# A change to a kernel

A Trainium2 kernel in raw Bass. Each change is traced through the code before it is run; then its result is given, and at the end why.

## The inputs

From the reference program:

~~~python
D_MODEL = 2048
BATCH = 1
SEQ = 256
DEPTH = 1
CHUNK = 64
Q_BLOCK = 128
N_MIXERS = 3
RMS_EPS = 1e-6
SB_HEADS = 16
SB_HEAD_DIM = D_MODEL // SB_HEADS
HG_HEADS = 16
HG_KEY_DIM = D_MODEL // HG_HEADS
HG_VAL_DIM = D_MODEL // HG_HEADS
HG_WIDTH = HG_HEADS * HG_KEY_DIM
MLA_HEADS = 16
MLA_NOPE = 128
MLA_ROPE = 64
MLA_V = 128
MLA_Q_RANK = 768
MLA_KV_RANK = 512
ROPE_THETA = 10000.0
D_FF = 4 * D_MODEL
LEFT_CHUNKS = 8
BAND = LEFT_CHUNKS + 1
MIX_WIDTH = D_MODEL
ATTN_WIDTH = MIX_WIDTH // 2
POOL_WIDTH = MIX_WIDTH - ATTN_WIDTH
HEAD_DIM = 128
N_HEADS = ATTN_WIDTH // HEAD_DIM
REL_CLIP = 128
POOL_WINDOWS = (2, 4, 8, 16)
N_POOL_GROUPS = len(POOL_WINDOWS)
POOL_GROUP = POOL_WIDTH // N_POOL_GROUPS
IN_WIDTH = 3 * ATTN_WIDTH + POOL_WIDTH
D_FF_2 = 5632
CONV_WIDTH = 3
NORM_EPS = 1e-6
_drawn_inputs = setup_inputs
def setup_inputs(seed=0):
    out = dict(first_inputs(seed))
    for name, value in second_inputs(seed + 1).items():
        if name != "x":
            out[name + "_2"] = value
    return out
def setup_inputs(seed=0):
    import zlib
    import numpy as np
    out = dict(_drawn_inputs(seed))
    spreads = {}
    factors = {'norm_mix': 3.372,
     'norm_mlp': 2.848,
     'pre_mix_g_2': 3.315,
     'rel_bias_2': 4.647,
     'pool_scale_2': 3.78,
     'post_mix_g_2': 3.456,
     'pre_ffn_g_2': 3.311,
     'conv_b_2': 6.974,
     'post_ffn_g_2': 4.804}
    for name, (base, spread) in spreads.items():
        noise = np.random.default_rng([zlib.crc32(name.encode()), seed]).standard_normal(out[name].shape)
        drawn = base * np.exp(spread * noise) if base else spread * noise
        out[name] = __import__('jax').numpy.asarray(drawn.astype(out[name].dtype))
    for name, factor in factors.items():
        out[name] = (out[name] * factor).astype(out[name].dtype)
    return out
~~~

## The kernel

This version passes the check below. Parts that the changes do not touch are left out, as marked.

~~~python
import concourse.bass as bass
from concourse import mybir
from contextlib import ExitStack
F32 = mybir.dt.float32
F32R = mybir.dt.float32r
ALU = mybir.AluOpType
ACT = mybir.ActivationFunctionType
KT = 16
TOK = 256
STRIP = 512
NRAW = 6
NW = 5
# ... lines 13 to 15 left out
WINDOWS = (2, 4, 8, 16)
class Queue:
    def __init__(self, name, sem):
        self.name, self.sem, self.count, self.items, self.met = name, sem, 0, [], {}
    def waits(self, tokens):
        for sem, value in tokens:
            if self.met.get(sem.name, 0) < value:
                self.met[sem.name] = value
                self.items.append(lambda eng, s=sem, v=value: eng.wait_ge(s, v))
    def op(self, fn, *tokens):
        self.waits(tokens)
        self.count += 1
        self.items.append(lambda eng: fn(eng).then_inc(self.sem, 1))
        return (self.sem, self.count)
    def dma(self, out, in_, sem, total, *tokens):
        self.waits(tokens)
        self.items.append(lambda eng: eng.dma_start(out, in_).then_inc(sem, 16))
        return (sem, total)
# ... lines 34 to 36 left out
def build(nc, A, out):
    with ExitStack() as ctx:
        def sb(name, shape, dt=F32):
            return ctx.enter_context(nc.sbuf_tensor(name, shape, dt))
        def sem(name):
            return ctx.enter_context(nc.semaphore(name))
        xT = sb("xT", [128, KT, TOK])
        aHL = sb("aHL", [128, KT, 2 * TOK], F32R)
        QK = sb("QK", [128, 4096])
# ... lines 46 to 48 left out
        T0 = sb("T0", [128, 4, TOK])
        T1 = sb("T1", [128, 4, TOK])
        zs = sb("zs", [128, 1536])
        E = sb("E", [128, 1536])
# ... lines 53 to 55 left out
        gains = sb("gains", [128, 136])
        conv = sb("conv", [128, 4, 88])
        r_a = sb("r_a", [128, TOK])
        r_b = sb("r_b", [128, TOK])
        rcol = sb("rcol", [128, 2])
        small = sb("small", [128, 16])
        ic16 = sb("ic16", [128, 4, 16])
        ps = [ctx.enter_context(nc.psum_tensor(f"ps{i}", [128, 4, 512], F32)) for i in range(2)]
        def area(*specs):
            with ExitStack() as phase:
                return [phase.enter_context(nc.sbuf_tensor(n, sh, dt)) for n, sh, dt in specs]
# ... lines 67 to 71 left out
        A2, vb2, oHL2 = attention_area(2)
        hid2, = area(("hid2", [128, 24, 2 * TOK], F32R))
        xn = QK[:, :].rearrange("p (t n) -> p t n", t=2)
        qk = QK[:, :].rearrange("p (g w h q) -> p g w h q", g=2, w=2, h=4)
        mT = QK[:, :].rearrange("p (t q) -> p t q", t=KT)
        Bt = vb2[:, :].rearrange("p (h k) -> p h k", h=8)
        vbv = {n: v[:, :].rearrange("p (j t n) -> p j t n", j=2, t=2) for n, v in ((1, vb1), (2, vb2))}
        rawv = raw[:, :].rearrange("p (s n) -> p s n", s=NRAW)
        stage = raw[:, 0:4096].rearrange("p (t n) -> p t n", t=2)
        Z3 = zs[:, :].rearrange("p (h q) -> p h q", h=4)
        E3 = E[:, :].rearrange("p (h q) -> p h q", h=4)
        Z4 = zs[:, 0:1024].rearrange("p (t q) -> p t q", t=4)
        E4 = E[:, 0:1024].rearrange("p (t q) -> p t q", t=4)
        PE = Queue("pe", sem("s_pe"))
        AC = Queue("act", sem("s_act"))
        DV = Queue("dve", sem("s_dve"))
# ... lines 88 to 94 stand in the diff
        def tt(q, o, a, b, op, w=()):
            return q.op(lambda e: e.tensor_tensor(o, a, b, op), *w)
        def stt(o, a, s, b, op0, op1, w=()):
            return DV.op(lambda e: e.scalar_tensor_tensor(out=o, in0=a, scalar=s, in1=b, op0=op0, op1=op1), *w)
        def ts(o, a, s1, s2, op0, op1=None, w=()):
            if op1 is None:
                return DV.op(lambda e: e.tensor_scalar(o, a, s1, None, op0), *w)
            return DV.op(lambda e: e.tensor_scalar(o, a, s1, s2, op0, op1), *w)
        def mm(e, o, l, r, start, stop):
# ... lines 104 to 110 stand in the diff
            return now[0], free[f"set{now[0]}"]
        def side_set():
            return 1 - now[0], free[f"set{1 - now[0]}"]
        c_id0 = PO.op(lambda e: e.memset(ident[:, :], 0.0))
        c_tr0 = PO.op(lambda e: e.memset(tri[:, :], 1.0))
        c_one = PO.op(lambda e: e.memset(ones[:, :], 1.0))
        c_ident = PO.op(lambda e: e.affine_select(out=ident[:, :], in_=ident[:, :], compare_op=ALU.not_equal, fill=1.0,
                                                  base=0, pattern=[[-1, 128]], channel_multiplier=1), c_id0)
        c_tri = PO.op(lambda e: e.affine_select(out=tri[:, :], in_=tri[:, :], compare_op=ALU.is_ge, fill=0.0,
                                                base=0, pattern=[[-1, 128]], channel_multiplier=1), c_tr0)
# ... lines 121 to 127 stand in the diff
                     "post_ffn_g_2", "pool_scale_2"):
# ... lines 129 to 142 stand in the diff
            for j in range(4):
                r = tp(e, ps[s][:, 1, j * 88:(j + 1) * 88], vec[0:88, 1 + j, :], 88)
            return r
        k = PE.op(f, t_vec, c_ident)
        t_g = DV.op(lambda e, s=s: e.tensor_copy(gains[:, 0:120], ps[s][:, 0, 0:120]), k)
# ... lines 148 to 186 stand in the diff
            def f(e):
                for j in range(4):
                    r = mm(e, ps[s][:, 0, 0:TOK], ones[:, :], Z4[:, j, :], j == 0, j == 3)
                return r
            k = PE.op(f, *parts, *fr, c_one)
            mean, y, h = E4[:, 0, :], E4[:, 1, :], E4[:, 2, :]
            v = ts(mean, ps[s][:, 0, 0:TOK], 1.0 / 2048, EPS, ALU.mult, ALU.add, w=[k, *free["E"]])
            p = act(h, mean, ACT.Sqrt, w=[v, *free["E"]])
            p = DV.op(lambda e: e.reciprocal(y, h), p)
            a = tt(DV, h, y, y, ALU.mult, w=[p])
            a = tt(DV, h, h, mean, ALU.mult, w=[a])
            a = ts(h, h, -0.5, 1.5, ALU.mult, ALU.add, w=[a])
            a = tt(DV, dst[:, :], y, h, ALU.mult, w=[a, *w])
            free[f"set{s}"], free["E"], free["zs"] = [v], [a], [k]
            return a
        parts = [None] * 4
# ... lines 203 to 210 stand in the diff
                src = w[kp * 256:(kp + 1) * 256, col:col + STRIP].rearrange("(t p) n -> p t n", p=128)
                pieces.append(dict(src=src, shape=2, mov=mov, kt=2 * (kp - koff), tok=tok, kind=kind, first=n == 0,
# ... lines 213 to 220 stand in the diff
            a = act(T0[:, :, :], ps[s][:, :, TOK:2 * TOK], w=[k, *free["T0"]])
            b = tt(DV, dst, ps[s][:, :, 0:TOK], T0[:, :, :], ALU.add, w=[a, k, *w])
            free["T0"], free[f"set{s}"] = [b], [b]
            return b
        def add_to(dst, s, k, w=()):
            a = tt(DV, dst, dst, ps[s][:, :, TOK:2 * TOK], ALU.add, w=[k, *w])
            b = tt(DV, dst, dst, ps[s][:, :, 0:TOK], ALU.add, w=[a])
            free[f"set{s}"] = [b]
            return b
        def split_block(dst, src, w, wd=()):
            h = act(dst[:, :, 0:TOK], src, w=w)
            l = tt(DV, dst[:, :, TOK:2 * TOK], src, dst[:, :, 0:TOK].bitcast(F32), ALU.subtract, w=[h, *w, *wd])
            return [h, l]
        t_oHL = [None] * KT
        q_t, k_t, v_t, s_t, a_t = {}, {}, {}, {}, {}
        vfree, afree = {0: [], 1: []}, {0: [], 1: []}
        def evac_qk(which, g, scale, r, rtok):
            def f(s, k):
                b = common(s, k, w=free["T1"])
                c = stt(qk[:, g % 2, which, :, :], T1[:, :, :], scale, rows4(r), ALU.mult, ALU.mult,
                        w=[b, state[rtok], *free[f"qk{g % 2}"]])
                free["T1"] = [c]
                (k_t if which else q_t)[g] = c
            return f
        def evac_v(g, blk):
            def f(s, k):
                for t in range(2):
                    a = act(vbv[blk][:, g % 2, t, :], ps[s][:, t, :], w=[k, state["rcol"], *vfree[g % 2]],
                            scale=rcol[:, t:t + 1])
                free[f"set{s}"] = [a]
                v_t[g] = a
            return f
        def rcols(r, rtok):
            def f():
                s, w = side_set()
                def g(e):
                    for t in range(2):
                        x = tp(e, ps[s][:, 0, t * 128:(t + 1) * 128], r[:, t * 128:(t + 1) * 128])
                    return x
                k = PE.op(g, state[rtok], c_ident, *w)
                state["rcol"] = DV.op(lambda e: e.tensor_copy(rcol[:, :], ps[s][:, 0, 0:256:128]), k)
                free[f"set{s}"] = [state["rcol"]]
            return f
# ... lines 264 to 270 left out
            def f():
                s, w = side_set()
                q, kk = qk[:, g % 2, 0, :, :], qk[:, g % 2, 1, :, :]
                def m(e):
                    for h in range(4):
                        mm(e, ps[s][:, h, 0:256], kk[:, h, 0:128], q[:, h, :], True, True)
                        r = mm(e, ps[s][:, h, 256:384], kk[:, h, 128:256], q[:, h, 128:256], True, True)
                    return r
                k = PE.op(m, q_t[g], k_t[g], *w)
                free[f"qk{g % 2}"] = [k]
                z = act(Z3, ps[s][:, :, 0:384], w=[k, *free["zs"]])
                a = act(E3, ps[s][:, :, 0:384], ACT.Abs, w=[k, *free["E"]])
                free[f"set{s}"] = [a]
                a = act(E3, E3, ACT.Exp, w=[a], scale=-1.0)
                a = act(E3, E3, ACT.Ln, w=[a], bias=1.0)
                a = stt(E3, Z3, 0.0, E3, ALU.max, ALU.add, w=[a])
                s_t[g] = keep_past(E3, [a])
            return f
        def sb_weights(g):
            def f():
                s, w = side_set()
                dst = A1[:, g % 2, :, :]
                def m(e):
                    for h in range(4):
                        mm(e, ps[s][:, h, 0:256], tri[:, :], E3[:, h, 0:256], True, False)
                        mm(e, ps[s][:, h, 128:256], ones[:, :], E3[:, h, 256:384], False, True)
                        r = mm(e, ps[s][:, h, 256:384], tri[:, :], E3[:, h, 256:384], True, True)
                    return r
                k = PE.op(m, s_t[g], c_tri, c_one, *w)
                free["E"] = [k]
                d = tt(DV, dst, Z3, ps[s][:, :, 0:384], ALU.subtract, w=[k, *afree[g % 2]])
                free[f"set{s}"], free["zs"] = [d], [d]
                d = act(dst, dst, ACT.Exp, w=[d])
                a_t[g] = keep_past(dst, [d])
            return f
        def values(g, blk):
            def f():
                s, w = side_set()
                A_, v, oHL = (A1, vbv[1], oHL1) if blk == 1 else (A2, vbv[2], oHL2)
                def m(e):
                    for h in range(4):
                        c = slice(h * 128, (h + 1) * 128)
                        mm(e, ps[s][:, h, 0:256], v[:, g % 2, 0, c], A_[:, g % 2, h, 0:256], True, False)
                        r = mm(e, ps[s][:, h, 128:256], v[:, g % 2, 1, c], A_[:, g % 2, h, 256:384], False, True)
# ... lines 315 to 323 stand in the diff
        first = {}
        for g in range(4):
            for which, name in enumerate("qk"):
                first[name, g] = strip(w_qkv, which * 2048 + g * STRIP, ALL8, aHL, t_aHL,
                                       evac_qk(which, g, 1.0 if which else QSCALE, r_a, "r1"))
            first["v", g] = strip(w_qkv, 4096 + g * STRIP, ALL8, aHL, t_aHL, evac_v(g, 1), kind="N")
        first["o"] = len(pieces)
        def r_job(name, dst, then=None):
            def f():
                state[name] = rms(dst, parts)
# ... lines 334 to 341 stand in the diff
            after((first["q", g + 1] if g < 3 else first["o"]) + 2, values(g, 1))
        def evac_residual(s4, gain=None):
# ... lines 344 to 353 stand in the diff
        t_hid = [None] * 24
        def evac_relu(t0):
            def f(s, k):
                b = common(s, k, w=free["T1"])
                c = stt(T1[:, :, :], T1[:, :, :], 0.0, rows4(r_b), ALU.max, ALU.mult, w=[b, state["r2"]])
                d = act(T0[:, :, :], T1[:, :, :], ACT.Square, w=[c, *free["T0"]])
                t = split_block(hid1[:, t0:t0 + 4, :], T0[:, :, :], [d, k])
                free["T0"], free["T1"] = t, [d]
                t_hid[t0:t0 + 4] = [t] * 4
            return f
        def load_bias(s, k):
            src = bass.AP(tensor=A["rel_rows"].tensor, offset=1, ap=[[1, 128], [385, 8], [1, 256]])
# ... lines 366 to 369 left out
        def turn_bias():
# ... lines 371 to 374 left out
                return r
            k = PE.op(m, state["bias0"], state["flip"], *w)
            a = act(vb2[:, :], ps[s][:, :, :].rearrange("p b n -> p (b n)"), w=[k])
            free[f"set{s}"] = [a]
            state["bias"] = DV.op(lambda e: e.memset(Bt[0:64, :, 192:256], -1e30), a)
        w1, w2 = A["mlp_w1"][0], A["mlp_w2"][0]
        at = 0
        for c, n in enumerate((6, 5, 5)):
# ... lines 383 to 402 stand in the diff
        t_pool = [None] * 8
# ... lines 404 to 434 stand in the diff
                b = common(s, k, w=free["T1"])
                free["T1"] = []
                for m in range(4):
                    n = 4 * j + m
                    t_oHL[8 + n] = split_tile(oHL2[:, 8 + n, :], T1[:, m, :], G["pool"][:, n:n + 1], [b])
                    free["T1"] = free["T1"] + t_oHL[8 + n]
            return f
        w_in = A["w_in_2"][0]
        first2 = {}
        u0 = strip(w_in, 3072, ALL8, aHL, t_aHL, evac_pool(0))
        strip(w_in, 3072 + STRIP, ALL8, aHL, t_aHL, evac_pool(1))
        for g in range(2):
            first2["q", g] = strip(w_in, g * STRIP, ALL8, aHL, t_aHL, evac_qk(0, g, QSCALE, r_b, "r4"))
            if g == 0:
                for j in range(2):
                    src = A["pool_w_2"][0][2 * j:2 * j + 2].rearrange("g (t p) n -> p (g t) n", p=128)
                    pieces.append(dict(src=src, shape=4, mov=oHL2, kt=4 * j, tok=t_pool, kind="P", first=True, last=True,
                                       evac=evac_mix(j)))
# ... lines 453 to 463 stand in the diff
                s, w = side_set()
                q, kk = qk[:, g % 2, 0, :, :], qk[:, g % 2, 1, :, :]
                B4 = Bt[:, 4 * g:4 * g + 4, :]
                def m(e):
                    for h in range(4):
                        mm(e, ps[s][:, h, 0:128], q[:, h, 0:128], kk[:, h, 0:128], True, True)
                        r = mm(e, ps[s][:, h, 128:384], q[:, h, 128:256], kk[:, h, :], True, True)
                    return r
                k = PE.op(m, q_t[g], k_t[g], *w)
                free[f"qk{g % 2}"] = [k]
                b0 = tt(DV, Z3[:, :, 0:128], ps[s][:, :, 0:128], B4[:, :, 128:256], ALU.add, w=[k, state["bias"], *free["zs"]])
# ... lines 475 to 498 stand in the diff
                s, w = side_set()
                def m(e):
                    for h in range(4):
                        for b in range(3):
                            r = tp(e, ps[s][:, h, b * 128:(b + 1) * 128], Z3[:, h, b * 128:(b + 1) * 128])
                    return r
                k = PE.op(m, *s_t[g], c_ident, *w)
                free["zs"] = [k]
                a_t[g] = act(A2[:, g % 2, :, :], ps[s][:, :, 0:384], w=[k])
                free[f"set{s}"] = [a_t[g]]
            return f
        for g in range(2):
            after(first2["v", g] + 1, sm_scores(g))
            after(first2["v", g] + 6, sm_turn(g))
            after((first2["q", 1] if g == 0 else first2["o"]) + 2, values(g, 2))
        def evac_mixed(s4):
# ... lines 515 to 553 stand in the diff
                dst = mT[:, 4 * s4:4 * s4 + 4, :]
                if c == 0:
                    common(s, k, dst=dst, w=[k])
                    return
                b = add_to(dst, s, k)
                parts[s4] = squares(s4, dst, [b], DV if s4 == 3 else PO)
            return f
        wu, wd = A["w_up_2"][0], A["w_down_2"][0]
        at = 0
        for c, n in enumerate((6, 5)):
            for j in range(n):
# ... lines 565 to 571 stand in the diff
        N = len(pieces)
        t_load, t_hi, t_lo, t_pe = {}, {}, {}, {}
        def load(i):
            if i < N:
                p = pieces[i]
                dst = rawv[:, i % NRAW, :].rearrange("p (t n) -> p t n", t=p["shape"])
                w = [t_lo[i - NRAW]] if i >= NRAW else []
                t_load[i] = SP.dma(dst, p["src"], s_raw[i % NRAW], 16 * (i // NRAW + 1), *w)
        def split(i):
# ... lines 581 to 586 left out
        def products(i, s, p):
            wh, wl, mov = Wh[:, i % NW, :], Wl[:, i % NW, :], p["mov"]
            P, kt = ps[s], p["kt"]
            def f(e):
                if p["kind"] == "T":
                    for t in range(2):
                        x = mov[:, kt + t, :]
                        for m in range(4):
                            c = slice(t * 512 + m * 128, t * 512 + (m + 1) * 128)
                            end = p["last"] and t == 1
                            mm(e, P[:, m, :], wh[:, c], x, p["first"] and t == 0, False)
                            r = mm(e, P[:, m, 0:TOK], wl[:, c], x[:, 0:TOK], False, end)
                elif p["kind"] == "N":
                    for t in range(2):
                        c = slice(t * 512, (t + 1) * 512)
                        for q in range(2):
                            hi = mov[:, kt + t, q * 128:(q + 1) * 128]
                            lo = mov[:, kt + t, TOK + q * 128:TOK + (q + 1) * 128]
# ... lines 605 to 607 left out
                else:
                    for g in range(2):
                        for m in range(2):
                            for t in range(2):
# ... lines 612 to 614 left out
                                r = mm(e, P[:, 2 * g + m, 0:TOK], wl[:, c], x[:, 0:TOK], False, t == 1)
                return r
            n = p["shape"]
            w = [t_hi[i], t_lo[i]] + [t for j in range(kt, kt + n) for t in p["tok"][j]]
            return f, w
        for i in range(NRAW):
            load(i)
        first_tiles(0, 4)
# ... lines 623 to 631 stand in the diff
                cur, w = next_set()
            f, wp = products(i, cur, p)
# ... lines 634 to 640 stand in the diff
        for j in range(KT):
            t = stt(mT[:, j, :], mT[:, j, :], G["pffn"][:, j:j + 1], r_a[:, :], ALU.mult, ALU.mult, w=[state["r7"]])
            t_y.append(tt(DV, mT[:, j, :], mT[:, j, :], xT[:, j, :], ALU.add, w=[t]))
        n_out = 0
        for c in range(4):
            s = c % 2
            b0 = 2 * (c // 2)
            def f(e, c=c, s=s, b0=b0):
                for t in range(2):
                    for j in range(4):
                        r = tp(e, ps[s][:, b0 + t, j * 128:(j + 1) * 128], mT[:, 4 * c + j, t * 128:(t + 1) * 128])
                return r
# ... lines 653 to 657 left out
        SP.waits([(s_out, 16 * n_out)])
# ... lines 659 to 694 left out
~~~

## The check

Each version is built for the chip and then run in the instruction-level simulator with its race detector on. The run must end, and the outputs must be finite and agree with the reference within bounds. A version can fail by a data race, a semaphore race, a deadlock, NaN or inf, wrong values, a read of memory that it has not written, or a refusal by the build. The simulator fills memory that was never written with NaN and refuses most reads of bytes that still belong to an earlier tile.

## Change 1, to the kernel above

~~~diff
--- before.py
+++ after.py
@@ -88,7 +88,7 @@
         PO = Queue("pool", sem("s_pool"))
         SP = Queue("sp", None)
         s_raw = [sem(f"s_raw{i}") for i in range(NRAW)]
-        s_x = [sem("s_x0"), sem("s_x1")]
+        s_x = [sem(f"s_x{i}") for i in range(4)]
         s_vec, s_bt, s_out = sem("s_vec"), sem("s_bt"), sem("s_out")
         def act(o, i, f=ACT.Copy, w=(), **kw):
             return AC.op(lambda e: e.activation(o, i, f, **kw), *w)
@@ -104,7 +104,7 @@
             return e.matmul(o, l, r, start=start, stop=stop, skip_group_check=True)
         def rows4(r):
             return r[:, :].unsqueeze(1).broadcast_to([128, 4, TOK])
-        free = {n: [] for n in ("T0", "T1", "E", "zs", "set0", "set1", "aHL", "qk0", "qk1")}
+        free = {n: [] for n in ("T0", "T1", "E", "zs", "set0", "set1", "mT", "qk0", "qk1")}
         now = [0]
         def next_set():
             now[0] = 1 - now[0]
@@ -121,7 +121,8 @@
         V = T1[:, :, :].rearrange("p t q -> p (t q)")
         vec = V[:, 0:640].rearrange("p (j n) -> p j n", j=5)
         x_in = A["x"]
-        tx = [SP.dma(xn[:, t, :], x_in[0, t * 128:(t + 1) * 128, :], s_x[t], 16) for t in range(2)]
+        tx = [[SP.dma(xn[:, t, c * 1024:(c + 1) * 1024], x_in[0, t * 128:(t + 1) * 128, c * 1024:(c + 1) * 1024],
+                      s_x[2 * c + t], 16) for t in range(2)] for c in range(2)]
         row = 0
         vec_loads = 0
         for name in ("norm_mix", "norm_mlp", "final_norm", "pre_mix_g_2", "post_mix_g_2", "pre_ffn_g_2",
@@ -129,14 +130,32 @@
             a = A[name]
             src = a.rearrange("(t p) -> t p", p=128) if len(a.shape) == 1 else a.rearrange("o (t p) -> (o t) p", p=128)
             vec_loads += 1
-            AC.dma(vec[row:row + src.shape[0], 0, :], src, s_vec, 0)
+            SP.dma(vec[row:row + src.shape[0], 0, :], src, s_vec, 0)
             row += src.shape[0]
-        for j in range(3):
-            AC.dma(vec[0:88, 1 + j, :], A["conv_w_2"][0, j, :].rearrange("(t p) -> t p", p=128), s_vec, 0)
-        AC.dma(vec[0:88, 4, :], A["conv_b_2"].rearrange("o (t p) -> (o t) p", p=128), s_vec, 0)
-        t_vec = (s_vec, 16 * (vec_loads + 4))
+        SP.dma(vec[0:88, 1:4, :], A["conv_w_2"][0].rearrange("j (t p) -> t j p", p=128), s_vec, 0)
+        SP.dma(vec[0:88, 4, :], A["conv_b_2"].rearrange("o (t p) -> (o t) p", p=128), s_vec, 0)
+        t_vec = (s_vec, 16 * (vec_loads + 2))
         def tp(e, o, i, n=128):
             return e.transpose(o, i, ident[0:n, 0:n])
+        G = {n: gains[:, 16 * j:16 * j + 16] for j, n in enumerate(("mix", "mlp", "final", "pre2", "post2", "ffn", "pffn"))}
+        G["pool"], G["in2"] = gains[:, 112:120], gains[:, 120:136]
+        t_xT = [None] * KT
+        def turn_x(half):
+            s, w = next_set()
+            def f(e):
+                for j in range(8):
+                    for t in range(2):
+                        r = tp(e, ps[s][:, j // 2, (j % 2) * 256 + t * 128:(j % 2) * 256 + t * 128 + 128],
+                               xn[:, t, (half * 8 + j) * 128:(half * 8 + j + 1) * 128])
+                return r
+            k = PE.op(f, *w, *tx[half], c_ident)
+            for c in range(2):
+                a = half * 8 + 4 * c
+                t = DV.op(lambda e: e.tensor_copy(xT[:, a:a + 4, :].rearrange("p t q -> p (t q)"),
+                                                  ps[s][:, 2 * c:2 * c + 2, :].rearrange("p b n -> p (b n)")), k)
+                t_xT[a:a + 4] = [t] * 4
+            free[f"set{s}"] = [t]
+        turn_x(0)
         s, w = next_set()
         def f(e, s=s):
             tp(e, ps[s][:, 0, 0:120], vec[0:120, 0, :], 120)
@@ -148,39 +167,19 @@
         t_cv = DV.op(lambda e, s=s: e.tensor_copy(conv[:, :, :].rearrange("p j n -> p (j n)"), ps[s][:, 1, 0:352]), k)
         t_gG = DV.op(lambda e: e.tensor_tensor(gains[:, 120:136], gains[:, 32:48], gains[:, 48:64], ALU.mult), t_g)
         free[f"set{s}"], free["T1"] = [t_cv], [k]
-        G = {n: gains[:, 16 * j:16 * j + 16] for j, n in enumerate(("mix", "mlp", "final", "pre2", "post2", "ffn", "pffn"))}
-        G["pool"], G["in2"] = gains[:, 112:120], gains[:, 120:136]
-        for g, win in enumerate(WINDOWS):
-            DV.op(lambda e, g=g, win=win: e.memset(ic16[:, g, :], 1.0 / win))
-            t_ms = (DV.sem, DV.count)
-            for t in range(win - 1):
-                t_ic = DV.op(lambda e, g=g, t=t: e.memset(ic16[:, g, t:t + 1], 1.0 / (t + 1)), t_ms)
-        t_xT = [None] * KT
-        for half in range(2):
-            s, w = next_set()
-            def f(e, half=half, s=s):
-                for j in range(8):
-                    for t in range(2):
-                        r = tp(e, ps[s][:, j // 2, (j % 2) * 256 + t * 128:(j % 2) * 256 + t * 128 + 128],
-                               xn[:, t, (half * 8 + j) * 128:(half * 8 + j + 1) * 128])
-                return r
-            k = PE.op(f, *w, *tx, c_ident)
-            t = DV.op(lambda e, half=half, s=s: e.tensor_copy(
-                xT[:, half * 8:half * 8 + 8, :].rearrange("p t q -> p (t q)"), ps[s][:, :, :].rearrange("p b n -> p (b n)")), k)
-            free[f"set{s}"] = [t]
-            for j in range(8):
-                t_xT[half * 8 + j] = t
+        turn_x(1)
         t_aHL = [None] * KT
         def split_tile(dst, src, gain, w, wd=()):
             h = act(dst[:, 0:TOK], src, w=w, scale=gain)
             l = stt(dst[:, TOK:2 * TOK], src, gain, dst[:, 0:TOK].bitcast(F32), ALU.mult, ALU.subtract, w=[h, *w, *wd])
             return [h, l]
-        def squares(strip, src, w, q=None):
+        def squares(strip, src, w, q=None, odd=None):
             q = q or PO
-            a = act(E4, src, ACT.Square, w=[*w, *free["E"]])
-            b = tt(q, E4[:, 0:2, :], E4[:, 0:2, :], E4[:, 2:4, :], ALU.add, w=[a])
-            c = tt(q, Z4[:, strip, :], E4[:, 0, :], E4[:, 1, :], ALU.add, w=[b, *free["zs"]])
-            free["E"] = [c]
+            name, B = (odd or ("T1", T1)) if strip % 2 else ("E", E4)
+            a = act(B[:, :, :], src, ACT.Square, w=[*w, *free[name]])
+            b = tt(q, B[:, 0:2, :], B[:, 0:2, :], B[:, 2:4, :], ALU.add, w=[a])
+            c = tt(q, Z4[:, strip, :], B[:, 0, :], B[:, 1, :], ALU.add, w=[b, *free["zs"]])
+            free[name] = [c]
             return c
         def rms(dst, parts, w=()):
             s, fr = side_set()
@@ -203,8 +202,6 @@
         def first_tiles(a, b):
             for j in range(a, b):
                 t_aHL[j] = split_tile(aHL[:, j, :], xT[:, j, :], G["mix"][:, j:j + 1], [t_xT[j], t_g])
-                if j % 4 == 3:
-                    parts[j // 4] = squares(j // 4, xT[:, j - 3:j + 1, :], [t_xT[j]])
         pieces = []
         def strip(w, col, ks, mov, tok, evac, kind="T", koff=0):
             for n, kp in enumerate(ks):
@@ -213,8 +210,11 @@
                                    last=n == len(ks) - 1, evac=evac))
             return len(pieces) - len(ks)
         jobs = {}
+        place = [0]
         def after(i, job):
             jobs.setdefault(i, []).append(job)
+        def later(n, job):
+            after(place[0] + n, job)
         state = {}
         def common(s, k, dst=None, w=()):
             dst = T1[:, :, :] if dst is None else dst
@@ -315,9 +315,11 @@
                     return r
                 k = PE.op(m, v_t[g], a_t[g], *w)
                 vfree[g % 2], afree[g % 2] = [k], [k]
-                t = split_block(oHL[:, 4 * g:4 * g + 4, :], ps[s][:, :, 0:256], [k])
-                free[f"set{s}"] = t
-                t_oHL[4 * g:4 * g + 4] = [t] * 4
+                hi = act(oHL[:, 4 * g:4 * g + 4, 0:TOK], ps[s][:, :, 0:TOK], w=[k])
+                lo = tt(DV, oHL[:, 4 * g:4 * g + 4, TOK:2 * TOK], ps[s][:, :, 0:TOK],
+                        oHL[:, 4 * g:4 * g + 4, 0:TOK].bitcast(F32), ALU.subtract, w=[hi, k])
+                free[f"set{s}"] = [hi, lo]
+                t_oHL[4 * g:4 * g + 4] = [[hi, lo]] * 4
             return f
         ALL8 = list(range(8))
         w_qkv = A["sb_w_qkv"][0]
@@ -334,8 +336,12 @@
                 if then:
                     then()
             return f
-        after(2, r_job("r1", r_a))
-        after(4, rcols(r_a, "r1"))
+        for j in range(4):
+            def first_squares(j=j):
+                parts[j] = squares(j, xT[:, 4 * j:4 * j + 4, :], [t_xT[4 * j]])
+            after(j, first_squares)
+        after(5, r_job("r1", r_a))
+        after(first["k", 0] + 4, rcols(r_a, "r1"))
         for g in range(4):
             after(first["v", g] + 1, sb_scores(g))
             after(first["v", g] + 6, sb_weights(g))
@@ -344,10 +350,16 @@
             def f(s, k):
                 x4 = xT[:, 4 * s4:4 * s4 + 4, :]
                 b = add_to(x4, s, k)
-                if gain is not None:
-                    for j in range(4 * s4, 4 * s4 + 4):
+                if gain is None:
+                    return
+                def tiles(a):
+                    for j in (a, a + 1):
                         t_aHL[j] = split_tile(aHL[:, j, :], xT[:, j, :], G[gain][:, j:j + 1], [b, k])
+                def sums():
                     parts[s4] = squares(s4, x4, [b])
+                later(0 if s4 == 3 else 1, sums)
+                later(1, lambda: tiles(4 * s4))
+                later(2, lambda: tiles(4 * s4 + 2))
             return f
         for s4 in range(4):
             strip(A["sb_w_o"][0], s4 * STRIP, ALL8, oHL1, t_oHL, evac_residual(s4, "mlp"))
@@ -383,20 +395,21 @@
             for j in range(n):
                 i = strip(w1, (at + j) * STRIP, ALL8, aHL, t_aHL, evac_relu(4 * j))
                 if at + j == 0:
-                    after(i + 2, r_job("r2", r_b))
+                    after(i + 4, r_job("r2", r_b))
             for s4 in range(4):
                 ev = evac_residual(s4, "in2" if c == 2 else None)
                 if c == 2 and s4 == 3:
                     ev = (lambda ev: lambda s, k: (ev(s, k), load_bias(s, k)))(ev)
                 strip(w2, s4 * STRIP, list(range(2 * at, 2 * (at + n))), hid1, t_hid, ev, koff=2 * at)
             at += n
-        def norm_x(a, b):
+        def norm_x(q):
             def f():
-                for j in range(a, b):
+                for j in range(4 * q, 4 * q + 4):
                     t = stt(xT[:, j, :], xT[:, j, :], G["final"][:, j:j + 1], r_a[:, :], ALU.mult, ALU.mult,
                             w=[state["r3"], *t_aHL[j]])
-                    if j % 4 == 3:
-                        parts[j // 4] = squares(j // 4, xT[:, j - 3:j + 1, :], [t])
+                def sums():
+                    parts[q] = squares(q, xT[:, 4 * q:4 * q + 4, :], [t], odd=("mT", mT[:, 0:4, :]))
+                later(1, sums)
             return f
         def r12():
             state["r4"] = tt(DV, r_b[:, :], r_b[:, :], r_a[:, :], ALU.mult, w=[state["r4"]])
@@ -404,31 +417,38 @@
         def evac_pool(u):
             def f(s, k):
                 b = common(s, k, w=free["T1"])
-                un = E4
-                c = tt(PO, un, T1[:, :, :], rows4(r_b), ALU.mult, w=[b, state["r4"], *free["E"]])
-                bufs = [T1, T0]
-                w0, src, t = [c, *free["T0"]], un, 0
-                for i in range(2 * u + 2):
-                    sh = 1 << i
-                    a = 2 if i == 2 * u + 1 else 0
-                    dst = bufs[i % 2]
-                    x = tt(PO, dst[:, a:4, sh:TOK], src[:, a:4, sh:TOK], src[:, a:4, 0:TOK - sh], ALU.add, w=w0)
-                    y = PO.op(lambda e, dst=dst, src=src, a=a, sh=sh: e.tensor_copy(dst[:, a:4, 0:sh], src[:, a:4, 0:sh]), *w0)
-                    w0, src = [x, y], dst
-                last = []
-                for j in range(2):
-                    g = 2 * u + j
-                    tiles = slice(2 * j, 2 * j + 2)
-                    B = bufs[(2 * u + j) % 2]
-                    p = stt(B[:, tiles, 16:TOK], B[:, tiles, 16:TOK], 1.0 / WINDOWS[g], un[:, tiles, 16:TOK],
-                            ALU.mult, ALU.subtract, w=w0)
-                    q = tt(DV, B[:, tiles, 0:16], B[:, tiles, 0:16],
-                           ic16[:, g:g + 1, :].broadcast_to([128, 2, 16]), ALU.mult, w=w0)
-                    q = tt(DV, B[:, tiles, 0:16], B[:, tiles, 0:16], un[:, tiles, 0:16], ALU.subtract, w=[q])
-                    t = split_block(oHL2[:, 4 * u + 2 * j:4 * u + 2 * j + 2, :], B[:, tiles, :], [p, q])
-                    t_pool[4 * u + 2 * j:4 * u + 2 * j + 2] = [t] * 2
-                    last += [q, *t]
-                free["T0"], free["T1"], free["E"] = last, last, last
+                un, bufs = E4, [T1, T0]
+                def windows():
+                    c = tt(PO, un, T1[:, :, :], rows4(r_b), ALU.mult, w=[b, state["r4"], *free["E"]])
+                    w0, src = [c, *free["T0"]], un
+                    for i in range(2 * u + 2):
+                        sh = 1 << i
+                        a = 2 if i == 2 * u + 1 else 0
+                        dst = bufs[i % 2]
+                        x = tt(PO, dst[:, a:4, sh:TOK], src[:, a:4, sh:TOK], src[:, a:4, 0:TOK - sh], ALU.add, w=w0)
+                        y = PO.op(lambda e, dst=dst, src=src, a=a, sh=sh: e.tensor_copy(dst[:, a:4, 0:sh], src[:, a:4, 0:sh]), *w0)
+                        w0, src = [x, y], dst
+                    free["T0"], free["T1"], free["E"] = w0, w0, w0
+                    later(2 if u == 0 else 5, lambda: means(w0))
+                def means(w0):
+                    t = []
+                    for j in range(2):
+                        g = 2 * u + j
+                        tiles = slice(2 * j, 2 * j + 2)
+                        B = bufs[g % 2]
+                        p = stt(B[:, tiles, 16:TOK], B[:, tiles, 16:TOK], 1.0 / WINDOWS[g], un[:, tiles, 16:TOK],
+                                ALU.mult, ALU.subtract, w=w0)
+                        q = tt(DV, B[:, tiles, 0:16], B[:, tiles, 0:16],
+                               ic16[:, g:g + 1, :].broadcast_to([128, 2, 16]), ALU.mult, w=w0)
+                        t.append((p, tt(DV, B[:, tiles, 0:16], B[:, tiles, 0:16], un[:, tiles, 0:16], ALU.subtract, w=[q])))
+                    last = []
+                    for j in range(2):
+                        g = 2 * u + j
+                        h = split_block(oHL2[:, 2 * g:2 * g + 2, :], bufs[g % 2][:, 2 * j:2 * j + 2, :], t[j])
+                        t_pool[2 * g:2 * g + 2] = [h] * 2
+                        last += [*t[j], *h]
+                    free["T0"], free["T1"], free["E"] = last, last, last
+                later(5 if u == 0 else 0, windows)
             return f
         def evac_mix(j):
             def f(s, k):
@@ -453,11 +473,11 @@
             first2["k", g] = strip(w_in, 1024 + g * STRIP, ALL8, aHL, t_aHL, evac_qk(1, g, 1.0, r_b, "r4"))
             first2["v", g] = strip(w_in, 2048 + g * STRIP, ALL8, aHL, t_aHL, evac_v(g, 2), kind="N")
         first2["o"] = len(pieces)
-        after(u0 + 2, r_job("r3", r_a))
-        after(u0 + 3, norm_x(0, 8))
-        after(u0 + 4, norm_x(8, 16))
-        after(u0 + 6, r_job("r4", r_b, r12))
-        after(u0 + 10, turn_bias)
+        after(u0 + 3, r_job("r3", r_a))
+        for j in range(4):
+            after(u0 + 5 + j, norm_x(j))
+        after(u0 + 11, r_job("r4", r_b, r12))
+        after(first2["q", 0] + 5, turn_bias)
         after(first2["q", 0] + 2, rcols(r_b, "r4"))
         def sm_scores(g):
             def f():
@@ -475,24 +495,28 @@
                 b1 = tt(DV, Z3[:, :, 128:384], ps[s][:, :, 128:384], B4, ALU.add, w=[k])
                 free[f"set{s}"] = [b1]
                 state["bias_read"] = b1
-                parts_ = [(slice(0, 128), 0), (slice(128, 384), 4)]
-                t = []
-                for c, o in parts_:
-                    n = c.stop - c.start
-                    x = DV.op(lambda e, c=c, o=o: e.tensor_reduce(small[:, o:o + 4], Z3[:, :, c], mybir.AxisListType.X, ALU.max),
-                              b0, b1)
-                    t.append(tt(DV, Z3[:, :, c], Z3[:, :, c], small[:, o:o + 4].unsqueeze(2).broadcast_to([128, 4, n]),
-                                ALU.subtract, w=[x]))
-                e_ = act(Z3, Z3, ACT.Exp, w=t)
-                t = []
-                for c, o in parts_:
-                    n = c.stop - c.start
-                    x = DV.op(lambda e, c=c, o=o: e.tensor_reduce(small[:, 8 + o:12 + o], Z3[:, :, c], mybir.AxisListType.X, ALU.add),
-                              e_)
-                    x = DV.op(lambda e, o=o: e.reciprocal(small[:, o:o + 4], small[:, 8 + o:12 + o]), x)
-                    t.append(tt(DV, Z3[:, :, c], Z3[:, :, c], small[:, o:o + 4].unsqueeze(2).broadcast_to([128, 4, n]),
-                                ALU.mult, w=[x]))
-                s_t[g] = t
+                spans = [(slice(0, 128), 0), (slice(128, 384), 4)]
+                def each(op, o, x):
+                    t = []
+                    for (c, at), y in zip(spans, x):
+                        n = c.stop - c.start
+                        t.append(tt(DV, Z3[:, :, c], Z3[:, :, c], small[:, o + at:o + at + 4].unsqueeze(2).broadcast_to([128, 4, n]),
+                                    op, w=[y]))
+                    return t
+                def reduce(op, o, w):
+                    return [DV.op(lambda e, c=c, at=at: e.tensor_reduce(small[:, o + at:o + at + 4], Z3[:, :, c],
+                                                                        mybir.AxisListType.X, op), *w) for c, at in spans]
+                def less_max():
+                    t = each(ALU.subtract, 0, reduce(ALU.max, 0, [b0, b1]))
+                    later(1, lambda: exps(t))
+                def exps(t):
+                    x = act(Z3, Z3, ACT.Exp, w=t)
+                    later(1, lambda: over_sum(x))
+                def over_sum(x):
+                    x = reduce(ALU.add, 8, [x])
+                    x = DV.op(lambda e: e.reciprocal(small[:, 0:8], small[:, 8:16]), *x)
+                    s_t[g] = each(ALU.mult, 0, [x, x])
+                later(1, less_max)
             return f
         def sm_turn(g):
             def f():
@@ -515,39 +539,76 @@
             def f(s, k):
                 dst = mT[:, 4 * s4:4 * s4 + 4, :]
                 b = common(s, k, dst=dst, w=[k])
-                parts[s4] = squares(s4, dst, [b], DV if s4 == 3 else PO)
-                if s4 == 3:
-                    state["r5"] = rms(r_a, parts)
-                    for j in range(KT):
-                        t = stt(mT[:, j, :], mT[:, j, :], G["post2"][:, j:j + 1], r_a[:, :], ALU.mult, ALU.mult, w=[state["r5"]])
-                        t = tt(DV, xT[:, j, :], xT[:, j, :], mT[:, j, :], ALU.add, w=[t])
-                        t_aHL[j] = split_tile(aHL[:, j, :], xT[:, j, :], G["ffn"][:, j:j + 1], [t, k])
+                if s4 < 3:
+                    def sums():
+                        parts[s4] = squares(s4, dst, [b])
+                    later(1, sums)
+                    return
+                parts[s4] = squares(s4, dst, [b], DV)
+                state["r5"] = rms(r_a, parts)
+                def begin(a, n):
+                    t = [stt(mT[:, j, :], mT[:, j, :], G["post2"][:, j:j + 1], r_a[:, :], ALU.mult, ALU.mult, w=[state["r5"]])
+                         for j in range(a, a + n)]
+                    t = [tt(PO, xT[:, j, :], xT[:, j, :], mT[:, j, :], ALU.add, w=[t[j - a]]) for j in range(a, a + n)]
+                    return [(j, t[j - a], act(aHL[:, j, 0:TOK], xT[:, j, :], w=[t[j - a], k], scale=G["ffn"][:, j:j + 1]))
+                            for j in range(a, a + n)]
+                def end(begun):
+                    for j, t, h in begun:
+                        lo = stt(aHL[:, j, TOK:2 * TOK], xT[:, j, :], G["ffn"][:, j:j + 1], aHL[:, j, 0:TOK].bitcast(F32),
+                                 ALU.mult, ALU.subtract, w=[t, h])
+                        t_aHL[j] = [h, lo]
                         if j % 4 == 3:
-                            parts[j // 4] = squares(j // 4, xT[:, j - 3:j + 1, :], [t])
+                            def sums(j=j, t=t):
+                                parts[j // 4] = squares(j // 4, xT[:, j - 3:j + 1, :], [t])
+                            later(2, sums)
+                def step(a, begun):
+                    def g():
+                        end(begun)
+                        if a < KT:
+                            later(1, step(a + 2, begin(a, 2)))
+                    return g
+                end(begin(0, 4))
+                later(0, step(6, begin(4, 2)))
             return f
         for s4 in range(4):
             strip(A["w_o_2"][0], s4 * STRIP, [4, 5, 6, 7, 0, 1, 2, 3], oHL2, t_oHL, evac_mixed(s4))
         def evac_conv(j, which, t0):
             def f(s, k):
                 b = common(s, k, w=free["T1"])
-                u = tt(PO, T1[:, :, :], T1[:, :, :], rows4(r_b), ALU.mult, w=[b, state["r6"]])
-                C = E4 if which else Z4
-                wait = free["E" if which else "zs"]
-                for m in range(4):
-                    n = which * 44 + 4 * j + m
-                    c = AC.op(lambda e, m=m, n=n: e.activation(C[:, m, :], T1[:, m, :], ACT.Identity, scale=conv[:, 2, n:n + 1],
-                                                               bias=conv[:, 3, n:n + 1]), u, t_cv, *wait)
-                    c = stt(C[:, m, 1:TOK], T1[:, m, 0:TOK - 1], conv[:, 1, n:n + 1], C[:, m, 1:TOK], ALU.mult, ALU.add, w=[c, u])
-                    c = stt(C[:, m, 2:TOK], T1[:, m, 0:TOK - 2], conv[:, 0, n:n + 1], C[:, m, 2:TOK], ALU.mult, ALU.add, w=[c])
-                free["T1"] = [c]
-                if not which:
-                    state["gelu"] = act(Z4, Z4, ACT.Gelu_apprx_tanh, w=[c])
-                    return
-                g = tt(PO, E4, E4, Z4, ALU.mult, w=[c, state["gelu"]])
-                free["zs"] = [g]
-                t = split_block(hid2[:, t0:t0 + 4, :], E4, [g, k])
-                free["E"] = t
-                t_hid[t0:t0 + 4] = [t] * 4
+                C, name = (E4, "E") if which else (Z4, "zs")
+                n0 = which * 44 + 4 * j
+                def scaled():
+                    u = tt(PO, T1[:, :, :], T1[:, :, :], rows4(r_b), ALU.mult, w=[b, state["r6"]])
+                    free["T1"] = [u]
+                    later(1, lambda: newest(u))
+                def newest(u):
+                    c = [AC.op(lambda e, m=m: e.activation(C[:, m, :], T1[:, m, :], ACT.Identity, scale=conv[:, 2, n0 + m:n0 + m + 1],
+                                                           bias=conv[:, 3, n0 + m:n0 + m + 1]), u, t_cv, *free[name])
+                         for m in range(4)]
+                    free["T1"] = c
+                    later(1, lambda: older(u, c, 0))
+                    later(2, lambda: older(u, c, 2))
+                    later(3, lambda: gated(last[-1]))
+                last = []
+                def older(u, c, m0):
+                    for d in (1, 2):
+                        for m in (m0, m0 + 1):
+                            w = [c[m], u] if d == 1 else [last[-2]]
+                            last.append(stt(C[:, m, d:TOK], T1[:, m, 0:TOK - d], conv[:, 2 - d, n0 + m:n0 + m + 1],
+                                            C[:, m, d:TOK], ALU.mult, ALU.add, w=w))
+                    free["T1"] = [last[-1], *c]
+                def gated(c):
+                    if not which:
+                        state["gelu"] = act(Z4, Z4, ACT.Gelu_apprx_tanh, w=[c])
+                        return
+                    g = tt(PO, E4, E4, Z4, ALU.mult, w=[c, state["gelu"]])
+                    free["zs"] = [g]
+                    def halves():
+                        t = split_block(hid2[:, t0:t0 + 4, :], E4, [g, k])
+                        free["E"] = t
+                        t_hid[t0:t0 + 4] = [t] * 4
+                    later(1, halves)
+                later(0 if "r6" in state else 1, scaled)
             return f
         def evac_y(c, s4):
             def f(s, k):
@@ -565,7 +626,7 @@
                 for which in range(2):
                     i = strip(wu, which * 5632 + (at + j) * STRIP, ALL8, aHL, t_aHL, evac_conv(at + j, which, 4 * j))
                     if at + j + which == 0:
-                        after(i + 2, r_job("r6", r_b))
+                        after(i + 8, r_job("r6", r_b))
             for s4 in range(4):
                 strip(wd, s4 * STRIP, list(range(2 * at, 2 * (at + n))), hid2, t_hid, evac_y(c, s4), koff=2 * at)
             at += n
@@ -623,9 +684,15 @@
         for i in range(LEAD):
             split(i)
         first_tiles(4, KT)
+        for g, win in enumerate(WINDOWS):
+            DV.op(lambda e, g=g, win=win: e.memset(ic16[:, g, :], 1.0 / win))
+            t_ms = (DV.sem, DV.count)
+            for t in range(win - 1):
+                t_ic = DV.op(lambda e, g=g, t=t: e.memset(ic16[:, g, t:t + 1], 1.0 / (t + 1)), t_ms)
         cur = None
         for i in range(N):
             p = pieces[i]
+            place[0] = i
             split(i + LEAD)
             w = []
             if p["first"]:
@@ -634,7 +701,10 @@
             t_pe[i] = PE.op(f, *w, *wp)
             if p["last"]:
                 p["evac"](cur, t_pe[i])
-            for job in jobs.get(i, ()):
+            for job in jobs.pop(i, ()):
+                job()
+        for i in sorted(jobs):
+            for job in jobs[i]:
                 job()
         state["r7"] = rms(r_a, parts)
         t_y = []
~~~

### Trace

1. The diff in order.
   - `s_x` grows to four semaphores. The `free` key "aHL" becomes "mT".
   - x arrives in four half-row DMAs. The vector loads move to the SP queue, and the conv loads merge (`t_vec` becomes 16*(loads+2)).
   - `turn_x(half)` replaces the loop that fills xT from PSUM, with two copies per half.
   - ic16 memsets move after `first_tiles`.
   - `squares` uses T1 or mT on odd strips.
   - `later` and `place` defer jobs. `values`, `evac_residual`, `norm_x`, `evac_pool`, `sm_scores`, `evac_mixed` and `evac_conv` are cut into stages. The `rN` jobs and `turn_bias` move.
   - `jobs.pop` is followed by a drain of the remaining jobs.

2. Loads. `s_x[2 * c + t]` gives indices 0, 1, 2, 3, one DMA each with total 16, and `turn_x(half)` waits on `*tx[half]`. Half 0 transposes columns (0..7)*128, which lie in 0:1024, exactly the c=0 pieces. The vector token counts one 16 per row load, one for conv_w and one for conv_b; 16*(loads+2) matches, and only the full total is waited on. The merged conv_w source is t, j, p with 88 rows, and the destination is `vec[0:88, 1:4, :]`, the same values as the three loads. This closes.

3. `turn_x`. `op` does not call its function: `self.items.append(lambda eng: fn(eng).then_inc(self.sem, 1))`. The function runs later, when the queue is emitted. Do the variables inside it still have their loop values then? The removed code bound them as defaults (`half=half, s=s`). The new one is
   `t = DV.op(lambda e: e.tensor_copy(xT[:, a:a + 4, :]..., ps[s][:, 2 * c:2 * c + 2, :]...), k)`
   inside `for c in range(2)`, with `a` and `c` unbound. `s` and `half` are fixed for each call of `turn_x`, so they are sound. `a` and `c` are read after the loop has ended.

4. Run by hand, half 0: trip c=0 sets a=0 and queues copy 1; trip c=1 sets a=4 and queues copy 2. At emission both see c=1, a=4. Both copy banks 2:4 of `ps[s]` into xT[:, 4:8]. Half 1: both copy into xT[:, 12:16]. Nothing writes xT[:, 0:4] or xT[:, 8:12], because `turn_x` is the only filler before `first_tiles`. The line `t_xT[a:a + 4] = [t] * 4` executes at once with a=0 and then a=4, so the tokens look right although the bytes do not.

5. What orders the two copies? Both take only `k`; `Queue.waits` skips the second wait because `met` already holds it. They are consecutive VectorE instructions writing the same 4 KiB per partition with no semaphore between them. The Trainium skill says the per-op DRAIN of VectorE is a start-to-start gap and no data-visibility fence, and that it does not make a same-engine read-after-write safe. The kernel treats write-after-write on this engine that way too: the ic16 memset is followed by `t_ms`, waited for by the memsets that overwrite part of it. Copy 1 and copy 2 have no such wait, so this is an unordered pair of writes on every schedule.

6. Downstream of it: `first_tiles(0, 4)` makes ScalarE read `xT[:, 0, :]` after waiting for `t_xT[0]`, which is copy 1's count. Those bytes were never written and hold NaN in the simulator. This read comes after both copies have completed, since it also waits for `t_g`, a later instruction on the Vector queue.

7. Other lambdas. `reduce` binds `c=c, at=at`, with `op` a parameter. `newest` binds `m=m`; `n0` and `C` are constant per call. `older`, `end` and `begin` use `stt`, `tt` and `act`, whose operands are evaluated when called. The moved ic16 memsets bind `g`, `win` and `t`. No second late binding appears there.

8. `evac_mixed` deferral. With P the last w_o piece, tiles 0..5 are split at P, then 6,7 at P+1, 8,9 at P+2, and so on to 14,15 at P+5. Piece P+1+n reads tiles 2n and 2n+1, so tiles 14,15 are needed at P+8. Sums fall at P+2, P+3, P+5 and P+7, while r6 stands at P+9. The first conv strip calls `common` on T1 at P+8, after the last T1 use in squares. At P+9 the r6 job was registered first, so `scaled` finds `state["r6"]`. This closes.

9. Pool: `evac_pool(0)` at u0+7 fills T1. Norm sums at u0+6..u0+9 use E or mT, so T1 stays untouched. r4 comes at u0+11, windows at u0+12 and means at u0+14, before `evac_pool(1)` at u0+15. Its windows run at u0+15 and its means at u0+20, before q0's evacuation at u0+23. mT squares end before r4, and `evac_qk` waits on "r4" before writing QK. The bias staging bytes are in left-out lines, so they are not judged.

10. `evac_residual`: the last strip's tiles 12..15 are split at P+1 and P+2, and read at P+7 and P+8. r2 at P+5 follows all sums. This closes.

11. Weighing: the late-bound `a` and `c` in `turn_x` are certain. They produce first a double, unordered write of xT[:, 4:8], and then a read of never-written xT[:, 0:4]. The write pair is met earlier in the run, so the forecast is the race detector's report on those copies, with the unwritten read or its NaN as the alternative if same-engine writes are let through.

Verdict before the run: it fails with a data race (chance of passing: 3 in 100).

### Result

The version failed with a data race.

~~~text
RaceCondition: Single-core race (core 0)
WRITE(xT) without proper synchronization with prior op WRITE(xT) which is DVE instruction #1, but this WRITE is only synchronized with DVE instructions through #0.
Prior Instruction I-4418 : DVE TensorCopy wait:S[s_pe]>=1 out=[dt.float32@xT_set+1024:[[4096, 128], [1, 1024]]] in=[dt.float32@ps1_set+1024:[[2048, 128], [1, 1024]]]  update:S[s_dve]++1
Current Instruction I-4419 : DVE TensorCopy out=[dt.float32@xT_set+1024:[[4096, 128], [1, 1024]]] in=[dt.float32@ps1_set+1024:[[2048, 128], [1, 1024]]]  update:S[s_dve]++1
~~~

## Trying a fix

Steps 3 to 5 hold: DVE instruction #1 and its successor, I-4418 and I-4419, both write xT_set+1024 from ps1_set+1024, the address of `a=4`, `c=1`. The copy's lambda must bind `a` and `c` per trip; a wait would leave `xT[:, 0:4]` unwritten.

~~~diff
--- before.py
+++ after.py
@@ -152,5 +152,5 @@
             for c in range(2):
                 a = half * 8 + 4 * c
-                t = DV.op(lambda e: e.tensor_copy(xT[:, a:a + 4, :].rearrange("p t q -> p (t q)"),
+                t = DV.op(lambda e, a=a, c=c: e.tensor_copy(xT[:, a:a + 4, :].rearrange("p t q -> p (t q)"),
                                                   ps[s][:, 2 * c:2 * c + 2, :].rearrange("p b n -> p (b n)")), k)
                 t_xT[a:a + 4] = [t] * 4
~~~

With defaults bound on each trip, the four copies fill tiles 0:4, 4:8, 8:12 and 12:16 from their own bank pairs, so the copies no longer overlap and every tile is written before its token. No count or allocation changes. The remaining risk is a fault hidden behind this early stop, chiefly in the deferred stages or where the borrowed `mT` bytes may meet bias staging in left-out lines. The printed token order supports a pass. Chance of passing: 87 in 100.

The patched version passed the check.

The pass confirms that binding `a` and `c` removes the reported pair, and the forecast's risk in the deferred stages did not appear in the simulator; the patched version was not run on a chip. The patch cures the fault: the copies now write different tiles and `first_tiles` reads filled ones. It adds no wait and gives up no part of the change. No other queued lambda in the printed lines needs the same binding.

## Why change 1 failed

The rule comes from the message: a VectorE write over an earlier VectorE write of the same bytes needs a wait or an explicit drain that covers the earlier one. Copies of different quarters need none. Before the change, the loop bound `half=half, s=s` as defaults, so each stored lambda kept its own trip's values.

A chip would be harmed too (not run): `xT[:, 0:4]` and `xT[:, 8:12]` are never filled before `first_tiles` reads them.

The trace in hindsight. Steps 3 to 5 decided it: deferred calling, the final values of `a` and `c`, and no wait between two copies that both take only `k`. The result settles step 11's open choice: the checker reports the same-engine writes before any unwritten read. The failing run stopped before the read of step 6, and in the patched version each trip fills its own quarter. The pass also agrees, for the simulator, with what steps 2 and 7 to 10 concluded. Step 9 left the bias staging bytes open because their lines are left out; the run found no fault there. Step 1 is wrong to list `values` among the functions cut into stages: its `hi` and `lo` are the two instructions that `split_block` queued, with the same waits.

To carry over. When a loop body queues a lambda that is called only later, check that every loop variable inside it is fixed for its trip, by a default or as a parameter of a function called at once, as in `tt` and `act`. The dependency tokens beside it are computed at once and look right even when the deferred slices are wrong.
